# A change to a kernel

A Trainium2 kernel in Tile for eight cores. Each change is traced through the code before it is run; then its result is given, and at the end why.

## The inputs

From the reference program:

~~~python
D_MODEL = 1024
BATCH = 1
SEQ = 1024
DEPTH = 1
DIFF_HEADS = 4
DIFF_HEAD_DIM = 64
DIFF_VAL_DIM = 2 * DIFF_HEAD_DIM
RET_HEADS = 4
RET_KEY_DIM = 64
RET_VAL_DIM = 128
D_FF = 256 * ((8 * D_MODEL // 3 + 255) // 256)
CONV_WIDTH = 3
Q_BLOCK = 128
RET_CHUNK = 128
NORM_EPS = 1e-6
SUBLN_EPS = 1e-5
SPLIT_SIZES = (
    DIFF_HEADS * DIFF_HEAD_DIM,
    DIFF_HEADS * DIFF_HEAD_DIM,
    DIFF_HEADS * DIFF_HEAD_DIM,
    DIFF_HEADS * DIFF_HEAD_DIM,
    DIFF_HEADS * DIFF_VAL_DIM,
    RET_HEADS * RET_KEY_DIM,
    RET_HEADS * RET_KEY_DIM,
    RET_HEADS * RET_VAL_DIM,
    RET_HEADS * RET_VAL_DIM,
    D_MODEL,
    D_MODEL,
)
D_IN = sum(SPLIT_SIZES)
kernel_name = 'hybrid_diffattn_retention_convffn'
_drawn_inputs = setup_float32
def setup_float32(seed: int = 0) -> dict:
    key = jax.random.key(0)
    ks = jax.random.split(key, 20)
    L, D, F = DEPTH, D_MODEL, D_FF
    nrm = lambda k, shape, fan: jax.random.normal(k, shape, jnp.float32) * (fan ** -0.5)
    gain = lambda k, shape: 1.0 + 0.02 * jax.random.normal(k, shape, jnp.float32)
    return {
        'x': jax.random.normal(ks[0], (BATCH, SEQ, D), jnp.float32),
        'g_mix': gain(ks[1], (L, D)),
        'w_in': nrm(ks[2], (L, D, D_IN), D),
        'lam_q1': 0.1 * jax.random.normal(ks[3], (L, DIFF_HEAD_DIM), jnp.float32),
        'lam_k1': 0.1 * jax.random.normal(ks[4], (L, DIFF_HEAD_DIM), jnp.float32),
        'lam_q2': 0.1 * jax.random.normal(ks[5], (L, DIFF_HEAD_DIM), jnp.float32),
        'lam_k2': 0.1 * jax.random.normal(ks[6], (L, DIFF_HEAD_DIM), jnp.float32),
        'g_diff_sub': gain(ks[7], (L, DIFF_VAL_DIM)),
        'w_diff_proj': nrm(ks[8], (L, DIFF_HEADS * DIFF_VAL_DIM, D), DIFF_HEADS * DIFF_VAL_DIM),
        'w_ret_proj': nrm(ks[9], (L, RET_HEADS * RET_VAL_DIM, D), RET_HEADS * RET_VAL_DIM),
        'w_out': nrm(ks[10], (L, D, D), D),
        'g_ffn': gain(ks[11], (L, D)),
        'w_up': nrm(ks[12], (L, D, 2 * F), D),
        'conv_w': nrm(ks[13], (L, CONV_WIDTH, 2 * F), CONV_WIDTH),
        'conv_b': 0.01 * jax.random.normal(ks[14], (L, 2 * F), jnp.float32),
        'w_down': nrm(ks[15], (L, F, D), F),
        'g_final': gain(ks[16], (D,)),
    }
def setup_float32(seed=0):
    import zlib
    import numpy as np
    out = dict(_drawn_inputs(seed))
    spreads = {}
    factors = {'lam_q1': 4.679,
     'lam_k1': 3.392,
     'lam_q2': 8.0,
     'g_diff_sub': 6.256,
     'g_ffn': 4.07,
     'conv_b': 8.0,
     'g_final': 2.861}
    for name, (base, spread) in spreads.items():
        noise = np.random.default_rng([zlib.crc32(name.encode()), seed]).standard_normal(out[name].shape)
        drawn = base * np.exp(spread * noise) if base else spread * noise
        out[name] = __import__('jax').numpy.asarray(drawn.astype(out[name].dtype))
    for name, factor in factors.items():
        out[name] = (out[name] * factor).astype(out[name].dtype)
    return out
def setup_inputs():
    return {k: jnp.asarray(v).astype(jnp.bfloat16) for k, v in setup_float32(0).items()}
~~~

## The kernel

This version passes the check below.

~~~python
import math
from contextlib import ExitStack
import numpy as np
from concourse import bass, mybir
from concourse.bass import Dst, Src
from concourse.bass import RemoteDMATransfer as Transfer
from concourse.libnrt import get_dma_mask_from_physical, logical_to_physical_core_id
from concourse.masks import make_identity
BF = mybir.dt.bfloat16
F32 = mybir.dt.float32
ACT = mybir.ActivationFunctionType
ALU = mybir.AluOpType
ENG = mybir.EngineType
GROUPS = [list(range(8))]
F = 2816
FH = F // 2
NF = FH // 128
LAM_INIT = 0.8 - 0.6 * math.exp(-0.3 * 0)
BIG = 1.0e30
K = 1024
SYNC = mybir.DependencyInfo(mybir.DependencyClass.Sync, mybir.DependencyReason.DATA)
def input_shard_spec():
    return {"w_down": (None, "hbm", None)}
def core_table():
    t = np.zeros((8, 8), np.float32)
    for r in range(8):
        h, p = r // 2, r % 2
        shift = 128.0 * (2 * p - 1)
        lg = math.log(1.0 - 2.0 ** (-5.0 - h))
        t[r, :6] = shift, -shift, -(2.0 ** (-8.0 * (h + 1.0) / 4)), lg, lg * shift, 1.0e6 * (1 - p)
    return t
def phys(arm, r):
    return logical_to_physical_core_id(
        arm.logical - arm.logical % 8 + r, arm.node_id_4, trn_type="TRN2"
    )
def engines(arm, r, n=16):
    m = get_dma_mask_from_physical(arm.pa.phys, phys(arm, r))
    return sum(1 << e for e in [e for e in range(16) if m >> e & 1][:n])
def split_engines(arm, ranks, per):
    taken, out = 0, {}
    for r in sorted(ranks, key=lambda r: (bin(engines(arm, r)).count("1"), r)):
        free = engines(arm, r) & ~taken
        mine = [e for e in range(16) if free >> e & 1][:per]
        assert len(mine) == per
        out[r] = sum(1 << e for e in mine)
        taken |= out[r]
    return out
def kernel(tc, ins, outs):
    nc = tc.nc
    PE, DVE, SC, GP = nc.tensor, nc.vector, nc.scalar, nc.gpsimd
    x = ins["x"][0]
    out = outs[0][0]
    pid = nc.sync.partition_id()
    h = nc.sync.snap(pid // 2)
    p = nc.sync.snap(pid % 2)
    ctx = ExitStack()
    with ctx:
        cons = ctx.enter_context(tc.sbuf_pool(name="cons", bufs=1))
        big = ctx.enter_context(tc.sbuf_pool(name="big", bufs=1))
        def at(shape, name, off):
            return big.tile(shape, BF, name=name, offset=off)
        wg = at([128, 8, 2, 512], "wg", 0)
        wdr = at([128, 2, 4, 512], "wdr", 16 * K)
        wo = at([128, 8, 1024], "wo", 24 * K)
        FG = [(0, 3), (3, 6), (6, 9), (9, 11)]
        wup, o = [], 40 * K
        for a, b in FG:
            wup.append(at([128, 8, 2, (b - a) * 128], f"wup{a}", o))
            o += 4 * K * (b - a)
        xall = at([128, 8, 1024], "xall", o)
        o += 16 * K
        wqk = at([128, 8, 4, 64], "wqk", o)
        wkr = at([128, 8, 2, 64], "wkr", o + 4 * K)
        wV = at([128, 3, 8, 128], "wV", o + 6 * K)
        o_early = o
        xo = [None] + [xall[:, i, :] for i in range(1, 4)]
        xT = xall[:, 4:8, :].rearrange("q a n -> q (a n)").rearrange("q (k n) -> q k n", k=8)
        fin = xall
        scal = cons.tile([128, 8], F32, name="scal")
        ident = cons.tile([128, 128], BF, name="ident")
        onesf = cons.tile([128, 128], F32, name="onesf")
        nhalf = cons.tile([128, 8], F32, name="nhalf")
        gtile = cons.tile([128, 128], BF, name="gtile")
        gT = cons.tile([128, 16], F32, name="gT")
        gfin = cons.tile([128, 1024], BF, name="gfin")
        gsub = cons.tile([128, 128], BF, name="gsub")
        lams = cons.tile([128, 4, 64], BF, name="lams")
        lamn = cons.tile([128, 1], F32, name="lamn")
        ctile = cons.tile([128, 128], BF, name="ctile")
        cT = cons.tile([128, 88], F32, name="cT")
        xm = cons.tile([128, 2, 1024], BF, name="xm")
        xTm = cons.tile([128, 8, 2, 128], BF, name="xTm")
        pk = cons.tile([128, 2048], BF, name="pk")
        par = cons.tile([128, 2048], BF, name="par")
        bias = cons.tile([128, 2, 512], F32, name="bias")
        dec = cons.tile([128, 2, 512], F32, name="dec")
        recv = cons.tile([128, 2, 4, 2, 128], BF, name="recv")
        mpar = cons.tile([128, 4, 128], BF, name="mpar")
        h2cat = cons.tile([128, 8, 260], BF, name="h2cat")
        halo = cons.tile([128, 2, 8, 2], BF, name="halo")
        zhalo = cons.tile([128, 8, 2], BF, name="zhalo")
        prt = cons.tile([128, 1024], BF, name="prt")
        x2 = cons.tile([128, 1024], F32, name="x2")
        xo[0] = x2[:, 0:512].bitcast(BF)
        gmix = h2cat[:].rearrange("q k n -> q (k n)")[:, 0:1024]
        table = nc.inline_tensor(core_table(), name="core_table")
        coll = ctx.enter_context(
            tc.collective(
                replica_groups=GROUPS,
                shared_outs=[
                    t[:] for t in (par, recv, mpar, h2cat, halo, prt, fin)
                ],
                sems=16,
            )
        )
        s_k, s_va, s_rv, s_a, s_r, s_m, s_h2, s_halo, s_p = coll.sems[:9]
        s_f = (None,) + tuple(coll.sems[9:16])
        late = ExitStack()
        att = late.enter_context(tc.sbuf_pool(name="att", bufs=1))
        ps = late.enter_context(tc.psum_pool(name="ps", bufs=2))
        S2 = lambda: ps.tile([128, 2, 512], F32, name="S2")
        A1 = lambda: ps.tile([128, 512], F32, name="a1")
        TR = lambda: ps.tile([128, 8, 128], BF, name="tr")
        TO = lambda: ps.tile([128, 512], F32, name="tr")
        def send(fn):
            for arm in tc.SwitchCoreId([ENG.Pool], n=128):
                fn(arm, arm.logical % 8)
        def to_partner(dst, src, sem):
            send(
                lambda arm, r: coll.remote_dma(
                    dst, src, remote_sem=sem, pid=phys(arm, r ^ 1) % 8,
                    routing_id=arm.pa.rid, dma_engine_mask=engines(arm, r ^ 1),
                )
            )
            coll.wait_inc(sem, 16, acquire=[dst])
        ctx.enter_context(
            tc.manual_schedule(
                engines={ENG.PE, ENG.DVE, ENG.Activation, ENG.Pool, ENG.SP}
            )
        )
        wk = ins["w_in"][0].rearrange("(k q) n -> q k n", q=128)
        recent = []
        later = []
        def ld(dst, src, depth=5):
            d = nc.sync.dma_start(out=dst, in_=src)
            if len(recent) >= depth:
                tc.add_manual_dep(d.ins, recent[-depth].ins.name, SYNC, reason="pace")
            recent.append(d)
            if later:
                sd, ss = later.pop(0)
                nc.sync.dma_start(out=sd, in_=ss)
        nc.scalar.dma_start(
            out=gtile[0:8, :], in_=ins["g_mix"][0].rearrange("(k q) -> k q", q=128)
        )
        nc.scalar.dma_start(
            out=gtile[8:16, :], in_=ins["g_ffn"][0].rearrange("(k q) -> k q", q=128)
        )
        def load_x(i):
            ld(xo[i], x[bass.ds(p * 128 + i * 256, 128), :])
        def load_w(dst, base, n, depth=5):
            ld(dst, wk[:, :, bass.ds(h * n + base, n)], depth)
        load_x(0)
        nc.sync.dma_start(out=scal[:], in_=table[bass.ds(pid, 1), :].to_broadcast([128, 8]))
        load_w(wqk[:, :, 2, :], 512, 64)
        load_w(wqk[:, :, 3, :], 768, 64)
        load_x(1)
        load_x(2)
        load_x(3)
        load_w(wqk[:, :, 0, :], 0, 64)
        load_w(wqk[:, :, 1, :], 256, 64)
        for j, n in enumerate(("lam_q1", "lam_k1", "lam_q2", "lam_k2")):
            later.append((lams[:, j, :], ins[n][0:1, :].to_broadcast([128, 64])))
        later.append((gsub[:], ins["g_diff_sub"][0:1, :].to_broadcast([128, 128])))
        for j in range(3):
            for g in range(2):
                later.append((
                    ctile[22 * j + 11 * g : 22 * j + 11 * g + 11, :],
                    ins["conv_w"][0, j, bass.ds(p * FH + g * F, FH)].rearrange(
                        "(f q) -> f q", q=128
                    ),
                ))
        for g in range(2):
            later.append((
                ctile[66 + 11 * g : 77 + 11 * g, :],
                ins["conv_b"][0, bass.ds(p * FH + g * F, FH)].rearrange("(f q) -> f q", q=128),
            ))
        load_w(wV[:, 0], 1024, 128)
        load_w(wkr[:, :, 0, :], 1536, 64)
        load_w(wkr[:, :, 1, :], 1792, 64)
        ld(xm[:, 1, :], x[bass.ds(pid * 128, 128), :], 2)
        ld(gmix[:], ins["g_mix"][0:1, :].to_broadcast([128, 1024]), 2)
        ld(xm[:, 0, :], x[bass.ds(h * 256 + 128 - p * 128, 128), :], 2)
        load_w(wV[:, 1], 2048, 128, 2)
        load_w(wV[:, 2], 2560, 128, 3)
        for g in (1, 0):
            for k in range(0, 8, 2):
                ld(
                    wg[:, k : k + 2, g, :],
                    wk[:, k : k + 2, bass.ds(p * 512 + 3072 + 1024 * g, 512)], 3,
                )
        for z, n in ((1, "w_ret_proj"), (0, "w_diff_proj")):
            v = ins[n][0].rearrange("(k q) n -> q k n", q=128)
            for k in (0, 2):
                ld(wdr[:, z, k : k + 2, :], v[:, k : k + 2, bass.ds(p * 512, 512)], 3)
        ld(gfin[:], ins["g_final"][:].unsqueeze(0).to_broadcast([128, 1024]), 3)
        for half in range(2):
            off = p * 512 if half == 0 else 512 - p * 512
            v = ins["w_out"][0][bass.ds(off, 512), :].rearrange("(k q) n -> q k n", q=128)
            for k in range(4):
                ld(wo[:, 4 * half + k, :], v[:, k, :], 3)
        wuv = ins["w_up"][0].rearrange("(k q) n -> q k n", q=128)
        for gi, (a, b) in enumerate(FG):
            for g in range(2):
                for k in range(0, 8, 2):
                    ld(
                        wup[gi][:, k : k + 2, g, :],
                        wuv[:, k : k + 2, bass.ds(p * FH + g * F + a * 128, (b - a) * 128)],
                        3 if gi < 2 else 2,
                    )
        warm = pk[:, 0:512]
        DVE.memset(warm, 0.0)
        wps = S2()
        for _ in range(8):
            PE.matmul(wps[:, 0, :], warm[:, 0:128], warm, start=True, stop=True)
        make_identity(nc, ident[:])
        GP.memset(nhalf[:], -0.5)
        dist = att.tile([128, 2, 512], F32, name="sb", bufs=2)
        GP.iota(
            dist[:], pattern=[[0, 2], [-256, 4], [-1, 128]], base=768, channel_multiplier=1,
            allow_small_or_imprecise_dtypes=True,
        )
        GP.memset(pk[64:128, 1024:1536], 0.0)
        GP.memset(zhalo[:], 0.0)
        GP.iota(
            dec[:], pattern=[[0, 2], [256, 4], [1, 128]], base=0, channel_multiplier=-1,
            allow_small_or_imprecise_dtypes=True,
        )
        GP.tensor_scalar(onesf[:], dec[:, 0, 0:128], 0.0, 1.0e6, ALU.is_lt, ALU.mult)
        GP.tensor_tensor(dec[:, 0, 0:128], dec[:, 0, 0:128], onesf[:], ALU.add)
        GP.tensor_scalar(dec[:, 1, 0:128], dec[:, 1, 0:128], scal[:, 5:6], None, ALU.add)
        GP.memset(onesf[:], 1.0)
        gps = ps.tile([128, 128], BF, name="tr")
        PE.transpose(gps[:, 0:16], gtile[0:16, :], ident[0:16, 0:16])
        DVE.tensor_copy(gT[:], gps[:, 0:16])
        def gTb(j):
            return gT[:, j : j + 4].unsqueeze(2).to_broadcast([128, 4, 128])
        DVE.tensor_scalar(dist[:, 1, :], dist[:, 1, :], scal[:, 0:1], None, ALU.add)
        msk = att.tile([128, 2, 512], F32, name="sb", bufs=2)
        DVE.tensor_scalar(msk[:], dist[:], 0.0, -BIG, ALU.is_lt, ALU.mult)
        junk = att.tile([128, 1024], BF, name="junk")
        def rstd(dst, mean, eps, extra=None):
            ms = att.tile([128, 4], F32, name="ms", bufs=4)
            c = mean.shape[-1]
            GP.tensor_scalar(ms[:, :c], mean, 1.0, eps, ALU.mult, ALU.add)
            if extra is not None:
                GP.tensor_tensor(ms[:, :c], ms[:, :c], extra, ALU.add)
            GP.tensor_tensor(dst, ms[:, :c], nhalf[:, :c], ALU.pow)
        r4 = att.tile([128, 4], F32, name="r4")
        r4h = att.tile([128, 4], F32, name="r4h")
        ss4 = att.tile([128, 4], F32, name="ss4")
        diag = att.tile([128, 4, 128], F32, name="A", bufs=2)
        RB = att.tile([128, 512], F32, name="RB")
        kps, qps = A1(), A1()
        Rps, last = S2(), S2()
        wqkf = wqk[:].rearrange("q k s n -> q k (s n)")
        wkrf = wkr[:].rearrange("q k s n -> q k (s n)")
        def xpose(i):
            t = TR()
            for k in range(8):
                PE.transpose(t[:, k, :], xo[i][:, k * 128 : (k + 1) * 128], ident[:])
            SC.activation(junk[:], xo[i], ACT.Square, scale=1.0 / 32, accum_out=ss4[:, i : i + 1])
            rstd(r4[:, i : i + 1], ss4[:, i : i + 1], 1e-6)
            for half in range(2):
                DVE.tensor_tensor(
                    xT[:, 4 * half : 4 * half + 4, i * 128 : (i + 1) * 128],
                    t[:, 4 * half : 4 * half + 4, :], gTb(4 * half), ALU.mult,
                )
                if i == 3:
                    mkdiag(2 + half)
        def kmm(i):
            for k in range(8):
                PE.matmul(
                    kps[:, i * 128 : (i + 1) * 128] if i < 3 else last[:, 0, 0:128],
                    wqkf[:, k, 128:256],
                    xT[:, k, i * 128 : (i + 1) * 128], start=(k == 0), stop=(k == 7),
                )
        def mkdiag(i):
            DVE.tensor_scalar(diag[:, i, :], ident[:], r4[:, i : i + 1], None, ALU.mult)
        def rmm(i):
            t = Rps[:, 0, i * 128 : (i + 1) * 128] if i < 3 else qps[:, 0:128]
            PE.matmul(t, onesf[:], diag[:, i, :], start=True, stop=True)
        def rcopy(a, b):
            src = Rps[:, 0, 0:384] if b < 4 else qps[:, 0:128]
            SC.copy(RB[:, a * 128 : b * 128], src)
        def kevac(a, b):
            s = slice(a * 128, b * 128)
            src = kps[:, 0:384] if b < 4 else last[:, 0, 0:128]
            DVE.scalar_tensor_tensor(pk[:, s], src, 0.125, RB[:, s], ALU.mult, ALU.mult)
        xpose(0)
        xpose(1)
        kmm(0)
        mkdiag(0)
        xpose(2)
        kmm(1)
        mkdiag(1)
        rmm(0)
        xpose(3)
        rmm(1)
        kmm(2)
        rmm(2)
        rcopy(0, 3)
        kevac(0, 3)
        rmm(3)
        rcopy(3, 4)
        kmm(3)
        qT = att.tile([128, 512], BF, name="qT")
        qrT = att.tile([64, 512], BF, name="qrT")
        kevac(3, 4)
        to_partner(par[:, 0:512], pk[:, 0:512], s_k)
        for k in range(8):
            PE.matmul(qps[:], wqkf[:, k, 0:128], xT[:, k, :], start=(k == 0), stop=(k == 7))
        DVE.scalar_tensor_tensor(bias[:], dist[:], scal[:, 2:3], msk[:], ALU.mult, ALU.add)
        DVE.tensor_tensor(qT[:], qps[:], RB[:], ALU.mult)
        DVE.tensor_scalar(r4h[:], r4[:], 0.5, None, ALU.mult)
        def rows(ps_t, s, blocks):
            for i in blocks:
                for k in range(8):
                    PE.matmul(
                        ps_t[:, i * 128 : (i + 1) * 128], xT[:, k, i * 128 : (i + 1) * 128],
                        wV[:, s, k, :], start=(k == 0), stop=(k == 7),
                    )
        def row_evac(dst, ps_t, r):
            for i in range(4):
                sl = slice(i * 128, (i + 1) * 128)
                SC.activation(dst[:, sl], ps_t[:, sl], ACT.Copy, scale=r[:, i : i + 1])
        kv = (pk, par)
        VA, KR, VR = 512, 1024, 1536
        sp, P, sums, es, Am, aTs, oT, ans = {}, {}, {}, {}, {}, {}, {}, {}
        def s_mm(i, s):
            n = (i + 1) * 128
            if i:
                sp[i, s] = S2()[:]
            else:
                if s == 0:
                    sp["both"] = S2()
                sp[i, s] = sp["both"][:, s, 0:256].rearrange("q (c n) -> q c n", c=2)
            for c in range(2):
                PE.matmul(
                    sp[i, s][:, c, 0:n], qT[64 * s : 64 * s + 64, i * 128 : (i + 1) * 128],
                    kv[c][64 * s : 64 * s + 64, 0:n], start=True, stop=True,
                )
        def s_max(i, s):
            n = (i + 1) * 128
            sb = att.tile([128, 2, 512], F32, name="sb", bufs=2)
            nmx = att.tile([128, 1], F32, name="nmx", bufs=4)
            DVE.tensor_tensor_reduce(
                out=sb[:, :, 0:n], in0=sp[i, s][:, :, 0:n], in1=bias[:, :, 512 - n : 512],
                scale=-1.0, scalar=3.0e38, op0=ALU.add, op1=ALU.min, accum_out=nmx[:],
            )
            sp[i, s] = sb, nmx
        def s_exp(i, s):
            n = (i + 1) * 128
            sb, nmx = sp[i, s]
            if s == 0:
                sums[i] = att.tile([128, 2], F32, name="sums", bufs=3)
            P[i, s] = att.tile([128, 2, 512], BF, name=f"P{s}", bufs=2)
            SC.activation(
                P[i, s][:, :, 0:n], sb[:, :, 0:n], ACT.Exp, bias=nmx[:], scale=-1.0,
                accum_out=sums[i][:, s : s + 1],
            )
        def s_mix(i):
            n = (i + 1) * 128
            rc = att.tile([128, 1], F32, name="rc", bufs=2)
            ncf = att.tile([128, 1], F32, name="ncf", bufs=2)
            es[i] = att.tile([128, 1], F32, name="es", bufs=3)
            DVE.reciprocal(rc[:], sums[i][:, 1:2])
            DVE.tensor_scalar(ncf[:], sums[i][:, 0:1], lamn[:], rc[:], ALU.mult, ALU.mult)
            DVE.tensor_scalar(
                es[i][:], sums[i][:, 0:1], sums[i][:, 0:1], 1e-5, ALU.mult, ALU.mult
            )
            Am[i] = att.tile([128, 2, 512], BF, name="A", bufs=2)
            p2 = P[i, 1][:, :, 0:n]
            DVE.tensor_scalar(p2, p2, ncf[:], None, ALU.mult)
            DVE.tensor_tensor(Am[i][:, :, 0:n], p2, P[i, 0][:, :, 0:n], ALU.add)
        def a_t(i):
            m = 2 * (i + 1)
            t = TR()
            aTs[i] = aT = att.tile([128, 8, 128], BF, name="aT", bufs=2)
            for mm in range(m):
                c, j = divmod(mm, i + 1)
                PE.transpose(t[:, mm, :], Am[i][:, c, j * 128 : (j + 1) * 128], ident[:])
            SC.copy(aT[:, 0:m, :], t[:, 0:m, :])
        def a_v(i):
            m = 2 * (i + 1)
            oT[i] = o = TO()
            for mm in range(m):
                c, j = divmod(mm, i + 1)
                PE.matmul(
                    o[:, 0:128], aTs[i][:, mm, :], kv[c][:, VA + j * 128 : VA + (j + 1) * 128],
                    start=(mm == 0), stop=(mm == m - 1),
                )
            sq = att.tile([128, 1], F32, name="dsq", bufs=2)
            rn = att.tile([128, 1], F32, name="drn", bufs=2)
            ans[i] = rn
            SC.activation(
                junk[:, 0:128], o[:, 0:128], ACT.Square, scale=128.0 ** -0.5, accum_out=sq[:]
            )
            GP.tensor_tensor(rn[:], sq[:], es[i][:], ALU.add)
            GP.tensor_tensor(rn[:], rn[:], nhalf[:, 0:1], ALU.pow)
        def a_norm(i):
            an = att.tile([128, 128], BF, name="an", bufs=2)
            DVE.scalar_tensor_tensor(
                an[:], oT[i][:, 0:128], ans[i][:], gsub[:], ALU.mult, ALU.mult
            )
            t = TR()
            PE.transpose(t[:, 0, :], an[:], ident[:])
            ant = att.tile([128, 128], BF, name="ant", bufs=2)
            SC.copy(ant[:], t[:, 0, :])
            def go(arm, r):
                hh, pp = r // 2, r % 2
                coll.remote_dma_fused(
                    [
                        Transfer(
                            dma_engine_mask=engines(arm, 2 * i, 8),
                            srcs=[Src(ant[:])],
                            dsts=[
                                Dst(
                                    recv[:, 0, hh, slot, :], rid=arm.pa.rid,
                                    pnc=phys(arm, q) % 8, write_sem=s_a.sem,
                                )
                                for slot, q in ((1, 2 * i + pp), (0, 2 * i + 1 - pp))
                            ],
                        )
                    ]
                )
            send(go)
        rp = att.tile([128, 4, 2, 512], BF, name="scr")
        rsp = {}
        def r_mm(j):
            w = (4 - j) * 128
            rsp[j] = t = S2()
            for c in range(2):
                PE.matmul(
                    t[:, c, 0:w], kv[c][0:64, KR + j * 128 : KR + (j + 1) * 128],
                    qrT[:, j * 128 : 512], start=True, stop=True,
                )
        def r_mul(j):
            w = (4 - j) * 128
            DVE.tensor_tensor(rp[:, j, :, 0:w], rsp[j][:, :, 0:w], dec[:, :, 0:w], ALU.mult)
        sg = att.tile([128, 512], BF, name="sg")
        def r_out():
            o = A1()
            for i in range(4):
                m = 0
                for j in range(i + 1):
                    for c in range(2):
                        PE.matmul(
                            o[:, i * 128 : (i + 1) * 128],
                            rp[:, j, c, (i - j) * 128 : (i - j + 1) * 128],
                            kv[c][:, VR + j * 128 : VR + (j + 1) * 128],
                            start=(m == 0), stop=(m == 2 * i + 1),
                        )
                        m += 1
            sq = att.tile([128, 4], F32, name="rsq")
            rn = att.tile([128, 4], F32, name="rrn")
            for i in range(4):
                SC.activation(
                    junk[:, 0:128], o[:, i * 128 : (i + 1) * 128], ACT.Square,
                    scale=128.0 ** -0.5, accum_out=sq[:, i : i + 1],
                )
            rstd(rn[:], sq[:], 1e-5)
            return o, rn
        def r_send(o, rn):
            rr = att.tile([128, 4, 128], BF, name="qT")
            t = TR()
            for i in range(4):
                DVE.scalar_tensor_tensor(
                    rr[:, i, :], o[:, i * 128 : (i + 1) * 128], rn[:, i : i + 1],
                    sg[:, i * 128 : (i + 1) * 128], ALU.mult, ALU.mult,
                )
                PE.transpose(t[:, i, :], rr[:, i, :], ident[:])
            rt = att.tile([128, 4, 128], BF, name="rt")
            SC.copy(rt[:], t[:, 0:4, :])
            def go(arm, r):
                hh, pp = r // 2, r % 2
                masks = split_engines(arm, [2 * i for i in range(4)], 4)
                coll.remote_dma_fused(
                    [
                        Transfer(
                            dma_engine_mask=masks[2 * i],
                            srcs=[Src(rt[:, i, :])],
                            dsts=[
                                Dst(
                                    recv[:, 1, hh, slot, :], rid=arm.pa.rid,
                                    pnc=phys(arm, q) % 8, write_sem=s_r.sem,
                                )
                                for slot, q in ((1, 2 * i + pp), (0, 2 * i + 1 - pp))
                            ],
                        )
                        for i in range(4)
                    ]
                )
            send(go)
        rm = att.tile([128, 2], F32, name="rm")
        ssm = att.tile([128, 2], F32, name="ssm")
        xg = [att.tile([128, 1024], BF, name="xn", bufs=2) for _ in range(2)]
        def mid_sq(s):
            SC.activation(
                junk[:], xm[:, s, :], ACT.Square, scale=1.0 / 32, accum_out=ssm[:, s : s + 1]
            )
        def xscale(s):
            DVE.tensor_scalar(xg[s][:], xg[s][:], rm[:, s : s + 1], None, ALU.mult)
        def mid_t(s):
            t = ps.tile([128, 8, 128], BF, name="a1")
            for k in range(8):
                PE.transpose(t[:, k, :], xg[s][:, k * 128 : (k + 1) * 128], ident[:])
            SC.copy(xTm[:, :, s, :], t[:])
        gy = {}
        def gate_mm(g, c):
            if c % 2 == 0:
                gy[g] = A1()
            for k in range(8):
                PE.matmul(
                    gy[g][:, (c % 2) * 256 : (c % 2) * 256 + 256],
                    wg[:, k, g, c * 128 : (c + 1) * 128],
                    xTm[:, k].rearrange("q s n -> q (s n)"),
                    start=(k == 0), stop=(k == 7),
                )
            if c % 2:
                SC.activation(
                    tg[:, g, c - 1 : c + 1, :], gy[g][:].rearrange("q (c n) -> q c n", c=2),
                    ACT.Tanh, scale=0.5,
                )
        mid_sq(1)
        GP.tensor_tensor(xg[1][:], xm[:, 1, :], gmix, ALU.mult)
        rstd(rm[:, 1:2], ssm[:, 1:2], 1e-6)
        lj = att.tile([128, 64], F32, name="lj")
        ls = att.tile([128, 2], F32, name="ls")
        le = att.tile([128, 2], F32, name="le")
        for j in range(2):
            DVE.tensor_tensor_reduce(
                out=lj[:], in0=lams[:, 2 * j, :], in1=lams[:, 2 * j + 1, :],
                scale=1.0, scalar=0.0, op0=ALU.mult, op1=ALU.add, accum_out=ls[:, j : j + 1],
            )
        SC.activation(le[:], ls[:], ACT.Exp)
        DVE.scalar_tensor_tensor(
            lamn[:], le[:, 1:2], -LAM_INIT, le[:, 0:1], ALU.add, ALU.subtract
        )
        DVE.tensor_scalar(gsub[:], gsub[:], 1.0 - LAM_INIT, None, ALU.mult)
        vaps = A1()
        rows(vaps, 0, (0, 1))
        s_mm(3, 0)
        s_mm(3, 1)
        rows(vaps, 0, (2, 3))
        s_max(3, 0)
        s_max(3, 1)
        s_exp(3, 0)
        s_exp(3, 1)
        row_evac(pk[:, VA : VA + 512], vaps, r4)
        to_partner(par[:, VA : VA + 512], pk[:, VA : VA + 512], s_va)
        GP.tensor_tensor(xg[0][:], xm[:, 0, :], gmix, ALU.mult)
        s_mm(2, 0)
        krps = A1()
        for k in range(8):
            PE.matmul(krps[:], wkrf[:, k, :], xT[:, k, :], start=(k == 0), stop=(k == 7))
        s_mm(2, 1)
        s_max(2, 0)
        s_exp(2, 0)
        vrps = A1()
        rows(vrps, 1, range(4))
        s_mix(3)
        SC.activation(dec[:, 0, :], dec[:, 0, :], ACT.Exp, scale=scal[:, 3:4])
        SC.activation(dec[:, 1, :], dec[:, 1, :], ACT.Exp, scale=scal[:, 3:4], bias=scal[:, 4:5])
        s_max(2, 1)
        s_exp(2, 1)
        DVE.scalar_tensor_tensor(
            pk[0:64, KR : KR + 512], krps[64:128, :], 0.125, RB[64:128, :], ALU.mult, ALU.mult
        )
        row_evac(pk[:, VR : VR + 512], vrps, r4)
        to_partner(par[:, KR:2048], pk[:, KR:2048], s_rv)
        DVE.tensor_tensor(qrT[:], krps[0:64, :], RB[0:64, :], ALU.mult)
        a_t(3)
        s_mm(1, 0)
        s_mm(1, 1)
        grps = A1()
        rows(grps, 2, (0, 1))
        a_v(3)
        s_mix(2)
        s_max(1, 0)
        s_exp(1, 0)
        rows(grps, 2, (2, 3))
        s_max(1, 1)
        s_exp(1, 1)
        xscale(1)
        a_t(2)
        s_mm(0, 0)
        s_mm(0, 1)
        a_norm(3)
        a_v(2)
        mid_t(1)
        s_mix(1)
        s_max(0, 0)
        s_exp(0, 0)
        s_max(0, 1)
        s_exp(0, 1)
        mid_sq(0)
        a_t(1)
        r_mm(0)
        r_mul(0)
        a_norm(2)
        rstd(rm[:, 0:1], ssm[:, 0:1], 1e-6)
        a_v(1)
        r_mm(1)
        s_mix(0)
        xscale(0)
        a_t(0)
        r_mul(1)
        gr2 = att.tile([128, 2, 512], BF, name="RB")
        grn, grt = gr2[:, 0, :], gr2[:, 1, :]
        DVE.tensor_tensor(
            grn.rearrange("q (i n) -> q i n", i=4), grps[:].rearrange("q (i n) -> q i n", i=4),
            r4h[:].unsqueeze(2).to_broadcast([128, 4, 128]), ALU.mult,
        )
        a_norm(1)
        mid_t(0)
        a_v(0)
        r_mm(2)
        r_mul(2)
        SC.activation(grt, grn, ACT.Tanh)
        tg = att.tile([128, 2, 4, 256], BF, name="tg")
        gate_mm(1, 0)
        r_mm(3)
        r_mul(3)
        a_norm(0)
        DVE.scalar_tensor_tensor(sg[:], grt, 1.0, grn, ALU.add, ALU.mult)
        gate_mm(1, 1)
        o, rn = r_out()
        gate_mm(1, 2)
        gate_mm(1, 3)
        r_send(o, rn)
        for c in range(4):
            gate_mm(0, c)
        coll.wait_inc(s_r, 32, acquire=[recv[:, 1]])
        coll.wait_inc(s_a, 64, acquire=[recv[:, 0]])
        cps = ps.tile([128, 128], BF, name="tr")
        PE.transpose(cps[:, 0:88], ctile[0:88, :], ident[0:88, 0:88])
        DVE.tensor_copy(cT[:], cps[:, 0:88])
        def proj(z, c, y, cw=None):
            cw = c if cw is None else cw
            for hh in range(4):
                PE.matmul(
                    y[:, c, :], wdr[:, z, hh, cw * 128 : (cw + 1) * 128],
                    recv[:, z, hh].rearrange("q s n -> q (s n)"),
                    start=(hh == 0), stop=(hh == 3),
                )
        def Y():
            return S2()[:].rearrange("q a n -> q (a n)").rearrange("q (c n) -> q c n", c=4)
        mr = att.tile([128, 4, 256], BF, name="P0", bufs=2)
        yr = Y()
        for c in range(4):
            proj(1, c, yr)
        DVE.scalar_tensor_tensor(mr[:], tg[:, 1], 1.0, yr, ALU.add, ALU.mult)
        mall = att.tile([128, 2, 4, 128], BF, name="P1", bufs=2)
        for c in range(4):
            ya = (A1, A1, TO, TO)[c]()
            proj(0, 0, ya[:].rearrange("q (c n) -> q c n", c=2), c)
            ma = att.tile([128, 256], BF, name="ma", bufs=2)
            DVE.scalar_tensor_tensor(ma[:], tg[:, 0, c, :], 1.0, ya[:, 0:256], ALU.add, ALU.mult)
            DVE.tensor_tensor(
                mall[:, :, c, :], ma[:].rearrange("q (s n) -> q s n", s=2),
                mr[:, c, :].rearrange("q (s n) -> q s n", s=2), ALU.add,
            )
        to_partner(mpar[:], mall[:, 0], s_m)
        xp = [S2(), S2()]
        for half in range(2):
            src = mall[:, 1] if half == 0 else mpar[:]
            for n in range(2):
                for k in range(4):
                    PE.matmul(
                        xp[n][:, 0, :], src[:, k, :],
                        wo[:, 4 * half + k, n * 512 : (n + 1) * 512],
                        start=(half == 0 and k == 0), stop=(half == 1 and k == 3),
                    )
        xs = att.tile([128, 2], F32, name="xs")
        r2 = att.tile([128, 1], F32, name="r2")
        h2n = att.tile([128, 1024], BF, name="xn", bufs=2)
        for n in range(2):
            sl = slice(n * 512, n * 512 + 512)
            DVE.scalar_tensor_tensor(
                x2[:, sl], xp[n][:, 0, :], 0.5, xm[:, 1, sl], ALU.mult, ALU.add
            )
            SC.activation(
                junk[:, sl], x2[:, sl], ACT.Square, scale=1.0 / 32, accum_out=xs[:, n : n + 1]
            )
        rstd(r2[:], xs[:, 0:1], 1e-6, extra=xs[:, 1:2])
        SC.activation(h2n[:, 0:512], x2[:, 0:512], ACT.Copy, scale=r2[:])
        DVE.tensor_scalar(h2n[:, 512:1024], x2[:, 512:1024], r2[:], None, ALU.mult)
        t = TR()
        for k in (4, 5, 6, 7, 0, 1, 2, 3):
            PE.transpose(t[:, k, :], h2n[:, k * 128 : (k + 1) * 128], ident[:])
        for half in (1, 0):
            DVE.tensor_tensor(
                h2cat[:, 4 * half : 4 * half + 4, 132:260], t[:, 4 * half : 4 * half + 4, :],
                gTb(8 + 4 * half), ALU.mult,
            )
        h2e = att.tile([128, 8, 2], BF, name="h2e")
        DVE.tensor_copy(h2e[:], h2cat[:, :, 258:260])
        def send_h2(arm, r):
            coll.remote_dma_fused(
                [
                    Transfer(
                        dma_engine_mask=engines(arm, r ^ 1),
                        pieces=[
                            (
                                [Src(h2cat[:, k, 132:260])],
                                [
                                    Dst(
                                        h2cat[:, k, 2:130], rid=arm.pa.rid,
                                        pnc=phys(arm, r ^ 1) % 8, write_sem=s_h2.sem,
                                    )
                                ],
                            )
                            for k in range(8)
                        ],
                    )
                ]
            )
            nxt = (r + 1) % 8
            dst = [(nxt, 1), (r if r % 2 == 0 else (r + 2) % 8, 0)]
            coll.remote_dma_fused(
                [
                    Transfer(
                        dma_engine_mask=engines(arm, nxt, 8),
                        srcs=[Src((zhalo if r == 7 else h2e)[:])],
                        dsts=[
                            Dst(
                                halo[:, slot], rid=arm.pa.rid, pnc=phys(arm, q) % 8,
                                write_sem=s_halo.sem,
                            )
                            for q, slot in dst
                        ],
                    )
                ]
            )
        send(send_h2)
        coll.wait_inc(s_h2, 16, acquire=[h2cat[:, :, 2:130]])
        coll.wait_inc(s_halo, 16, acquire=[halo[:]])
        late.close()
        ff = ctx.enter_context(tc.sbuf_pool(name="ff", bufs=2, reuse_waits="tile"))
        fp = ctx.enter_context(tc.psum_pool(name="fp", bufs=2, reuse_waits="tile"))
        wdn = [
            at([128, NF, 512], "wdn0", o_early),
            at([128, NF, 512], "wdn1", 0),
        ]
        wdv = ins["w_down"][0].rearrange("(f q) n -> q f n", q=128)
        for n in range(2):
            for a, b in FG:
                ld(wdn[n][:, a:b, :], wdv[:, a:b, n * 512 : (n + 1) * 512], 1)
        def cw(j, g, f):
            c = j * 22 + g * 11 + f
            return cT[:, c : c + 1]
        act = ff.tile([128, NF, 2, 128], BF, name="act", bufs=1)
        us, zs = {}, {}
        def up(f, lo, hi):
            gi = [i for i, (a, e) in enumerate(FG) if a <= f < e][0]
            fo = f - FG[gi][0]
            for g in range(2):
                if (f, g) not in us:
                    us[f, g] = fp.tile([128, 2, 130], F32, name="u", bufs=4)
                u = us[f, g][:].rearrange("q s n -> q (s n)")
                for k in range(8):
                    PE.matmul(
                        u[:, lo:hi], wup[gi][:, k, g, fo * 128 : (fo + 1) * 128],
                        h2cat[:, k, lo:hi], start=(k == 0), stop=(k == 7),
                    )
        def conv(f):
            for g in range(2):
                u = us[f, g]
                t1 = ff.tile([128, 2, 128], F32, name=f"t1{g}")
                t2 = ff.tile([128, 2, 128], F32, name=f"t2{g}")
                z = zs[f, g] = ff.tile([128, 2, 128], F32, name=f"z{g}")
                SC.activation(
                    t1[:], u[:, :, 2:130], ACT.Identity, scale=cw(2, g, f), bias=cw(3, g, f)
                )
                DVE.scalar_tensor_tensor(
                    t2[:], u[:, :, 1:129], cw(1, g, f), t1[:], ALU.mult, ALU.add
                )
                DVE.scalar_tensor_tensor(
                    z[:], u[:, :, 0:128], cw(0, g, f), t2[:], ALU.mult, ALU.add
                )
        def gate(f):
            sl = ff.tile([128, 2, 128], F32, name="sl")
            SC.activation(sl[:], zs[f, 0][:], ACT.Silu)
            GP.tensor_tensor(act[:, f], sl[:], zs[f, 1][:], ALU.mult)
        up(0, 132, 260)
        up(1, 132, 260)
        DVE.tensor_copy(h2cat[:, :, 0:2], halo[:, 0])
        DVE.tensor_copy(h2cat[:, :, 130:132], halo[:, 1])
        up(0, 0, 132)
        up(1, 0, 132)
        for f in range(NF):
            if f > 1:
                up(f, 0, 260)
            conv(f)
            if f:
                gate(f - 1)
        gate(NF - 1)
        D = lambda: fp.tile([128, 512], F32, name="d", bufs=4)
        dpar = [D(), D()]
        for f in range(NF):
            for n in range(2):
                PE.matmul(
                    dpar[n][:], act[:, f, 0, :], wdn[n][:, f, :],
                    start=(f == 0), stop=(f == NF - 1),
                )
        po = ff.tile([128, 1024], BF, name="po", bufs=1)
        SC.copy(po[:, 0:512], dpar[0][:])
        DVE.tensor_copy(po[:, 512:1024], dpar[1][:])
        to_partner(prt[:], po[:], s_p)
        y = ff.tile([128, 1024], F32, name="y", bufs=1)
        yg = ff.tile([128, 1024], F32, name="yg", bufs=1)
        yo = ff.tile([128, 1024], BF, name="yo", bufs=1)
        yj = ff.tile([128, 512], BF, name="yj", bufs=1)
        ys = ff.tile([128, 4], F32, name="ys", bufs=1)
        yt = ff.tile([128, 4], F32, name="yt", bufs=1)
        xr = ff.tile([128, 1024], F32, name="xr", bufs=1)
        CH = [(0, 512), (512, 768), (768, 1024)]
        for ci, (a, b) in enumerate(CH):
            n, o = divmod(a, 512)
            down = D()
            for f in range(NF):
                PE.matmul(
                    down[:, 0 : b - a], act[:, f, 1, :], wdn[n][:, f, o : o + b - a],
                    start=(f == 0), stop=(f == NF - 1),
                )
            if ci == 0:
                DVE.tensor_tensor(xr[:], x2[:], prt[:], ALU.add)
            DVE.tensor_tensor(y[:, a:b], down[:, 0 : b - a], xr[:, a:b], ALU.add)
            SC.activation(
                yj[:, 0 : b - a], y[:, a:b], ACT.Square, scale=1.0 / 32,
                accum_out=ys[:, ci : ci + 1],
            )
            DVE.tensor_tensor(yg[:, a:b], y[:, a:b], gfin[:, a:b], ALU.mult)
            if ci == 0:
                GP.tensor_scalar(yt[:, 0:1], ys[:, 0:1], 1.0, 1e-6, ALU.mult, ALU.add)
            else:
                GP.tensor_tensor(
                    yt[:, ci : ci + 1], yt[:, ci - 1 : ci], ys[:, ci : ci + 1], ALU.add
                )
        GP.tensor_tensor(yt[:, 3:4], yt[:, 2:3], nhalf[:, 0:1], ALU.pow)
        SC.activation(yo[:, 0:384], yg[:, 0:384], ACT.Copy, scale=yt[:, 3:4])
        DVE.tensor_scalar(yo[:, 384:1024], yg[:, 384:1024], yt[:, 3:4], None, ALU.mult)
        for arm in tc.SwitchCoreId([ENG.Pool, ENG.SP], n=128):
            r = arm.logical % 8
            if r:
                coll.remote_dma(
                    fin[:, r, :], yo[:], remote_sem=s_f[r], pid=phys(arm, 0) % 8,
                    routing_id=arm.pa.rid, dma_engine_mask=engines(arm, 0),
                )
            else:
                nc.sync.dma_start(out=out[0:128, :], in_=yo[:])
                for q in range(1, 8):
                    n = bin(get_dma_mask_from_physical(phys(arm, q), arm.pa.phys)).count("1")
                    coll.wait_inc(s_f[q], n, acquire=[fin[:, q, :]])
                    nc.sync.dma_start(out=out[q * 128 : (q + 1) * 128, :], in_=fin[:, q, :])
~~~

## The check

Each version is built for the chip and then run in the instruction-level simulator with its race detector on. The run must end, and the outputs must be finite and agree with the reference within bounds. A version can fail by a data race, a semaphore race, a deadlock, NaN or inf, wrong values, a read of memory that it has not written, or a refusal by the build. The simulator fills memory that was never written with NaN and refuses most reads of bytes that still belong to an earlier tile. Tile gives a tile its slot at its first write; tiles of one tag take their slots in the order in which the code first writes them, while other ready work may be reordered; a deadlock over slots is found when the kernel is built.

## Change 1, to the kernel above

~~~diff
--- before.py
+++ after.py
@@ -188,8 +188,8 @@
         load_w(wkr[:, :, 0, :], 1536, 64)
         load_w(wkr[:, :, 1, :], 1792, 64)
         ld(xm[:, 1, :], x[bass.ds(pid * 128, 128), :], 2)
+        ld(xm[:, 0, :], x[bass.ds(h * 256 + 128 - p * 128, 128), :], 2)
         ld(gmix[:], ins["g_mix"][0:1, :].to_broadcast([128, 1024]), 2)
-        ld(xm[:, 0, :], x[bass.ds(h * 256 + 128 - p * 128, 128), :], 2)
         load_w(wV[:, 1], 2048, 128, 2)
         load_w(wV[:, 2], 2560, 128, 3)
         for g in (1, 0):
@@ -448,42 +448,43 @@
             w = (4 - j) * 128
             DVE.tensor_tensor(rp[:, j, :, 0:w], rsp[j][:, :, 0:w], dec[:, :, 0:w], ALU.mult)
         sg = att.tile([128, 512], BF, name="sg")
-        def r_out():
-            o = A1()
-            for i in range(4):
+        rsq = att.tile([128, 4], F32, name="rsq")
+        rrn = att.tile([128, 4], F32, name="rrn")
+        rr = att.tile([128, 4, 128], BF, name="qT")
+        rt = att.tile([128, 4, 128], BF, name="rt")
+        def r_out(o, a, b):
+            for i in range(a, b):
                 m = 0
                 for j in range(i + 1):
                     for c in range(2):
                         PE.matmul(
-                            o[:, i * 128 : (i + 1) * 128],
+                            o[:, (i - a) * 128 : (i - a + 1) * 128],
                             rp[:, j, c, (i - j) * 128 : (i - j + 1) * 128],
                             kv[c][:, VR + j * 128 : VR + (j + 1) * 128],
                             start=(m == 0), stop=(m == 2 * i + 1),
                         )
                         m += 1
-            sq = att.tile([128, 4], F32, name="rsq")
-            rn = att.tile([128, 4], F32, name="rrn")
-            for i in range(4):
+            for i in range(a, b):
                 SC.activation(
-                    junk[:, 0:128], o[:, i * 128 : (i + 1) * 128], ACT.Square,
-                    scale=128.0 ** -0.5, accum_out=sq[:, i : i + 1],
-                )
-            rstd(rn[:], sq[:], 1e-5)
-            return o, rn
-        def r_send(o, rn):
-            rr = att.tile([128, 4, 128], BF, name="qT")
+                    junk[:, 0:128], o[:, (i - a) * 128 : (i - a + 1) * 128], ACT.Square,
+                    scale=128.0 ** -0.5, accum_out=rsq[:, i : i + 1],
+                )
+            rstd(rrn[:, a:b], rsq[:, a:b], 1e-5)
+        def r_send(o, a, b):
             t = TR()
-            for i in range(4):
+            for i in range(a, b):
                 DVE.scalar_tensor_tensor(
-                    rr[:, i, :], o[:, i * 128 : (i + 1) * 128], rn[:, i : i + 1],
+                    rr[:, i, :], o[:, (i - a) * 128 : (i - a + 1) * 128], rrn[:, i : i + 1],
                     sg[:, i * 128 : (i + 1) * 128], ALU.mult, ALU.mult,
                 )
                 PE.transpose(t[:, i, :], rr[:, i, :], ident[:])
-            rt = att.tile([128, 4, 128], BF, name="rt")
-            SC.copy(rt[:], t[:, 0:4, :])
+            SC.copy(rt[:, a:b, :], t[:, a:b, :])
             def go(arm, r):
                 hh, pp = r // 2, r % 2
-                masks = split_engines(arm, [2 * i for i in range(4)], 4)
+                if b - a > 1:
+                    masks = split_engines(arm, [2 * i for i in range(4)], 4)
+                else:
+                    masks = {2 * a: engines(arm, 2 * a, 4)}
                 coll.remote_dma_fused(
                     [
                         Transfer(
@@ -497,7 +498,7 @@
                                 for slot, q in ((1, 2 * i + pp), (0, 2 * i + 1 - pp))
                             ],
                         )
-                        for i in range(4)
+                        for i in range(a, b)
                     ]
                 )
             send(go)
@@ -532,8 +533,9 @@
                     ACT.Tanh, scale=0.5,
                 )
         mid_sq(1)
+        mid_sq(0)
+        rstd(rm[:], ssm[:], 1e-6)
         GP.tensor_tensor(xg[1][:], xm[:, 1, :], gmix, ALU.mult)
-        rstd(rm[:, 1:2], ssm[:, 1:2], 1e-6)
         lj = att.tile([128, 64], F32, name="lj")
         ls = att.tile([128, 2], F32, name="ls")
         le = att.tile([128, 2], F32, name="le")
@@ -592,52 +594,54 @@
         s_max(1, 1)
         s_exp(1, 1)
         xscale(1)
-        a_t(2)
-        s_mm(0, 0)
-        s_mm(0, 1)
-        a_norm(3)
-        a_v(2)
-        mid_t(1)
-        s_mix(1)
-        s_max(0, 0)
-        s_exp(0, 0)
-        s_max(0, 1)
-        s_exp(0, 1)
-        mid_sq(0)
-        a_t(1)
-        r_mm(0)
-        r_mul(0)
-        a_norm(2)
-        rstd(rm[:, 0:1], ssm[:, 0:1], 1e-6)
-        a_v(1)
-        r_mm(1)
-        s_mix(0)
         xscale(0)
-        a_t(0)
-        r_mul(1)
         gr2 = att.tile([128, 2, 512], BF, name="RB")
         grn, grt = gr2[:, 0, :], gr2[:, 1, :]
         DVE.tensor_tensor(
             grn.rearrange("q (i n) -> q i n", i=4), grps[:].rearrange("q (i n) -> q i n", i=4),
             r4h[:].unsqueeze(2).to_broadcast([128, 4, 128]), ALU.mult,
         )
-        a_norm(1)
+        a_t(2)
+        s_mm(0, 0)
+        s_mm(0, 1)
+        a_norm(3)
+        r_mm(0)
+        a_v(2)
+        s_mix(1)
+        s_max(0, 0)
+        s_exp(0, 0)
+        s_max(0, 1)
+        s_exp(0, 1)
+        mid_t(1)
+        a_t(1)
+        r_mul(0)
+        a_norm(2)
         mid_t(0)
-        a_v(0)
-        r_mm(2)
-        r_mul(2)
-        SC.activation(grt, grn, ACT.Tanh)
+        a_v(1)
+        r_mm(1)
+        s_mix(0)
         tg = att.tile([128, 2, 4, 256], BF, name="tg")
         gate_mm(1, 0)
+        r_mul(1)
+        a_t(0)
+        a_norm(1)
+        r_mm(2)
+        SC.activation(grt, grn, ACT.Tanh)
+        a_v(0)
+        r_mul(2)
+        DVE.scalar_tensor_tensor(sg[:], grt, 1.0, grn, ALU.add, ALU.mult)
+        gate_mm(1, 1)
+        oA = A1()
+        r_out(oA, 0, 3)
+        a_norm(0)
         r_mm(3)
         r_mul(3)
-        a_norm(0)
-        DVE.scalar_tensor_tensor(sg[:], grt, 1.0, grn, ALU.add, ALU.mult)
-        gate_mm(1, 1)
-        o, rn = r_out()
         gate_mm(1, 2)
+        oB = TO()
+        r_out(oB, 3, 4)
+        r_send(oA, 0, 3)
         gate_mm(1, 3)
-        r_send(o, rn)
+        r_send(oB, 3, 4)
         for c in range(4):
             gate_mm(0, c)
         coll.wait_inc(s_r, 32, acquire=[recv[:, 1]])
~~~

### Trace

1. The hunks, in order.
   - Loads: the `xm[:, 0, :]` load moves ahead of the `gmix` load. Both stay on the SP queue with depth 2.
   - `r_out`/`r_send`: these become range versions `(o, a, b)`. `rsq`, `rrn`, `rr` (tag `qT`) and `rt` are created once, outside. PSUM columns become `(i - a) * 128`. A single-block send uses `engines(arm, 2 * a, 4)`.
   - The transfer list becomes `range(a, b)`.
   - `mid_sq(0)` joins `mid_sq(1)`, and one `rstd(rm[:], ssm[:])` covers both columns.
   - Main order: `xscale(0)`, `gr2` (tag `RB`) and its `grn` write move up. `mid_t`, `r_mm`, `r_mul`, `a_*` and `gate_mm` are reordered. `oA = A1()` serves blocks 0–2 and `oB = TO()` (tag `tr`) serves block 3.

2. Loads. Does the swap expose an unwritten read? `mid_sq(0)` reads `xm[:, 0, :]` and the `xg` products read `gmix`. Each load is emitted before its reader, and Tile orders them. `gmix` lies in `h2cat`, which the partner writes remotely in `send_h2`. That send follows the partner's use of `mpar`, which this core sends only after `tg`, and `tg` rests on both `xg` tiles. The last `gmix` read, `GP.tensor_tensor(xg[0][:], xm[:, 0, :], gmix, ALU.mult)`, is therefore ordered before the remote write.

3. Statistics. `rstd(rm[:], ssm[:], 1e-6)` has c = 2, so it uses `ms[:, :2]` and `nhalf[:, :2]`, within widths 4 and 8. Both `ssm` columns are written by the two `mid_sq` calls just before. `junk` is overwritten by two consecutive ACT instructions and never used as data. The Pool engine touches only SBUF here. `xscale(0)` reads `rm[:, 0:1]` and `xg[0]`; the latter is written on Pool after the `s_va` exchange, well before in the code. Closed.

4. Semaphore `s_r`. The wait is `coll.wait_inc(s_r, 32, ...)`. For each i, a sender (hh, pp) targets q = 2i+pp (slot 1) and q = 2i+1-pp (slot 0), so each core receives one message from each of 8 senders. Before, each message ran on 4 engines: 8 × 4 = 32. Now i = 0, 1, 2 still use `masks[2 * i]` with 4 engines. For i = 3, `engines(arm, 6, 4)` takes the first four bits of the mask to rank 6. Could that mask have fewer than four? `split_engines` takes 4 free engines from that same mask under `assert len(mine) == per`, so it has at least four. Receivers 0–5 get 32 from the first send; receivers 6 and 7 get 32 from the second. The engines of the two sends may overlap, but the one wait asks for the whole count. The Trainium skill's DMA page says only the full count means the data landed, and no wait asks for a partial value. `s_a` stays at 8 senders × 8 engines = 64.

5. `rt` and `rr`. Can `SC.copy(rt[:, 3:4, :], ...)` disturb the first send still in flight? The first send reads `rt[:, 0..2, :]`; the second copy writes index 3 only, so the bytes are disjoint. `rr` follows the same pattern: 0–2, then 3. `rr` shares tag `qT` (both 1024 bytes per partition). Its `tile()` call now precedes several reads of the old `qT`, but the slot comes at first write, in `r_send(oA, 0, 3)`. The last `qT` reader is `s_mm(0, 1)`, earlier on PE. No wait on a later instruction.

6. Tag `RB`. `gr2` takes 2 × 512 × 2 = 2048 bytes, as `RB` has 512 × 4. `RB` readers are `kevac`, `qT`, the `pk` KR write and `qrT`; all come before `a_t(3)`, and the `grn` write now follows `xscale(0)`. `grps` is complete after `rows(grps, 2, (2, 3))`, and `r4h` was written long before. Closed.

7. Tag `a1`, two banks.
   - Order: vaps, krps, vrps, grps, mid_t(1), mid_t(0), gy[1] first, oA, gy[1] second, gy[0], gy[0], then `ya`.
   - mid_t(1) needs vrps freed by `row_evac`: earlier. mid_t(0) needs grps freed by the `grn` read, which comes before it.
   - gy[1] first needs mid_t(1)'s `SC.copy`: earlier. `oA` needs mid_t(0)'s copy: earlier.
   - gy[1] second is first written in `gate_mm(1, 2)` and needs the Tanh of `gate_mm(1, 1)`: earlier.
   - gy[0] first needs a slot freed by `gate_mm(1, 3)`'s Tanh or by `r_send(oA, 0, 3)`: both earlier; gy[0] second takes the remaining one.

   No cycle.

8. Tag `tr`, two banks.
   - a_v(3) holds one slot until a_norm(3), with a_t(2) in the other. `an` frees o3 on DVE before the transpose's tile is written.
   - a_v(2) uses a_t(2)'s slot after its copy; a_t(1) uses a_norm(3)'s. Then a_norm(2), a_v(1), a_t(0), a_norm(1), a_v(0) repeat that pattern.
   - After a_norm(0), its `t` is freed by `SC.copy(ant...)`. `oB` takes one slot. The `t` of `r_send(oA)` takes the other.
   - Does the `t` of `r_send(oB)` deadlock? It needs either `oB`, read by the DVE product before the transpose, or the earlier `t`, freed by `SC.copy(rt[:, 0:3, :], ...)`. Both precede it.

9. Tag `S2`. The two s_mm(1,·) tiles are freed by `s_max(1, 0)` and `s_max(1, 1)`. "both" takes one slot, and `r_mm(0)`, now earlier, takes the other. `r_mm(1)` needs "both", freed by `s_max(0, 1)`, earlier. `r_mm(2)` needs `r_mul(0)` and `r_mm(3)` needs `r_mul(1)`; both are earlier. `yr` needs `r_mul(2)`.

10. SBUF rings in the new order.
    - `drn` has two: a_v(1) needs a_norm(3), a_v(0) needs a_norm(2); both precede.
    - `es` and `sums` have three: index 0 needs index 3, consumed by a_v(3) and s_mix(3).
    - `A` has two: s_mix(1) after a_t(3), s_mix(0) after a_t(2).
    - `P` has two: s_exp(0, ·) after s_mix(2).
    - `ant` has two: each reuse waits on an earlier send, which needs only its local source.

11. Data order for retention. `r_out(oA, 0, 3)` reads `rp[:, j]` for j ≤ 2, and `r_mul(0)`, `r_mul(1)`, `r_mul(2)` all precede it. For i = 2, j = 0 the columns are 256:384 of width 512; for j = 2 they are 0:128 of 256. `r_out(oB, 3, 4)` has m from 0 to 7, with stop at 2·3+1 = 7, after `r_mul(3)`. Destinations are oA columns 0:384 and oB columns 0:128.
    - Groups in the `oA` bank run one after another. By the PSUM page, a later `first_mm` clears bits, not data, so finished sums stay.
    - ACT's Square on column i is emitted after all of that tile's matmuls, so no engine shares the bank with a PE write.
    - `t[:, 3:4, :]` is the only part copied in the last send, and it is written by the transpose at index 3.
    - `sg` is written after `grt`, before both sends.

12. Gates. `gate_mm` multiplies both `xTm` slots. `mid_t(1)` and `mid_t(0)` both precede `gate_mm(1, 0)`, and `tg` is bound immediately before. The names `o, rn` are no longer bound there; later code rebinds `o` by `divmod` and does not read `rn`.

13. Pool order. `rstd` for block 3 precedes `r_send(oA)`, and a_norm(0)'s send precedes that. Its input needs only `r_mul(3)` and PE, which wait for no later Pool instruction. The receive waits come after both sends on every core, so no circular wait forms between cores.

14. Weighing. No fault was found. The riskiest new access is the second send's four-engine mask against the `s_r` count of 32; it is closed by `masks = {2 * a: engines(arm, 2 * a, 4)}`, which keeps four increments per message. The next riskiest, `oB` in the two-slot `tr` tag, is closed by the DVE read that precedes the last transpose. The version is expected to pass.

Verdict before the run: it passes the check (chance of passing: 90 in 100).

### Result

The version passed the check.

## Why change 1 passed

A near version failed with a semaphore race:

~~~text
concourse.bass_interp.WorkerRaceCondition: Worker process crashed during simulation: 7 (exit code 1)
Worker 7 raised bass_rust.SemaphoreRace: PE (I-2069) waits for semaphore $105 collective_4_88 >= 32, which can be met by core 6 (I-1898) (incremented it to 8), core 1 (I-1903) (incremented it to 16), core 0 (I-1902) (incremented it to 24), core 7 (I-1899) (incremented it to 32) and also by core 1 (I-1903) (incremented it to 16), core 0 (I-1902) (incremented it to 24), core 7 (I-1899) (incremented it to 32), core 2 (I-1904) (incremented it to 40): on hardware the wait may pass after either.
~~~

From that version to this one:

~~~diff
--- before.py
+++ after.py
@@ -485,5 +485,5 @@
                     masks = split_engines(arm, [2 * i for i in range(4)], 4)
                 else:
-                    masks = {2 * a: engines(arm, 2 * a, 8)}
+                    masks = {2 * a: engines(arm, 2 * a, 4)}
                 coll.remote_dma_fused(
                     [
~~~

The risk sits in the split of one four-block send into two. `coll.wait_inc(s_r, 32, acquire=[recv[:, 1]])` declares one total per core, and a core in group i is fed by one message from each of eight senders, so the eight messages must add 32 in all: 4 each here, where every sender uses the same number of engines. Blocks 0 to 2 keep `split_engines(arm, [2 * i for i in range(4)], 4)`; block 3 now goes alone, and `masks = {2 * a: engines(arm, 2 * a, 4)}` cuts its mask to four engines: 8 × 4 = 32, which only all eight arrivals reach.

The near version has `engines(arm, 2 * a, 8)` there. Block 3 goes to cores 6 and 7, and the failing worker is 7. The message shows steps of 8: cores 6, 1, 0 and 7 bring the semaphore to 32, or 1, 0, 7 and 2 supply 32 counted from 8 to 40. Eight messages would add 64, so a wait for 32 can pass after different halves, with other blocks of `recv[:, 1]` still missing. The rule, that a wait must not be satisfiable by different sets of increments, comes from the message; that `wait_inc`, as called here, only announces a count which readers of its `acquire` buffers then wait for is a settled fact of the tool.

The slots also hold: `oB` is read by the DVE product before the last transpose needs a bank.

On a chip. No chip run of this version is shown, and a pass in the simulator leaves that open.

The trace in hindsight. The forecast was right. Step 4 decided it: 8 × 4 = 32 on every core, with the mask to rank 6 long enough because `split_engines` asserts four from it. The near run confirms that this count was the sensitive point. Step 2 holds: it orders the `gmix` read before the remote write through `mpar` and `tg`, and the code bears this out, since `mall` needs `tg` and `send_h2` follows the `mpar` exchange. Step 10 is true but incomplete in "`P` has two: s_exp(0, ·) after s_mix(2)": the tiles run 3, 2, 1, 0, so s_exp(0, ·) reuses index 2, but s_exp(1, ·) reuses index 3, after s_mix(3), which the step omits; both hold. Step 13 is wrong that the input of block 3's `rstd` "needs only `r_mul(3)` and PE": `rsq[:, 3:4]` is written by ACT's Square, after the matmuls. That Square is emitted before the `rstd` and waits for no later Pool instruction, so the conclusion stands. The pass settles the slot doubts of steps 7 to 10 for the build and the simulated run.

To carry over. When one remote send is split into several that feed the same semaphore, recount for each receiver senders × engines per message against the announced total, including the arm whose mask is chosen separately.
